# A change to a kernel

A Trainium2 kernel in Tile. Each change is traced through the code before it is run; then its result is given, and at the end why.

## The inputs

From the reference program:

~~~python
D_MODEL = 1024
BATCH = 1
SEQ = 128
DEPTH = 2
DEC_BATCH = 1
DEC_SEQ = 512
PAST_LEN = 128
GRID_W = 64
D_MIX = D_MODEL
W_SSM = D_MIX // 4
W_SWA = D_MIX // 4
W_AX = D_MIX // 4
W_FNET = D_MIX - W_SSM - W_SWA - W_AX
HEAD_DIM = 64
N_Q_HEADS = W_SWA // HEAD_DIM
N_KV_HEADS = 2
Q_PER_KV = N_Q_HEADS // N_KV_HEADS
KV_W = N_KV_HEADS * HEAD_DIM
SSM_GROUP = 16
N_SSM_GROUPS = W_SSM // SSM_GROUP
SSM_STATE = 64
WINDOW = 128
Q_BLOCK = 128
ROPE_BASE = 10000.0
D_FF = 2816
N_MOD = 9
EPS = 1e-6
P_IN = W_SSM + W_SWA + 2 * KV_W + W_AX + 2 * KV_W + W_FNET
kernel_name = "hybrid_diffusion_parallel_heads_step"
~~~

The reference program's inputs, by name, type and shape:

~~~text
x_prompt: float32 [1, 128, 1024]
x_sample: float32 [1, 512, 1024]
cache_swa_kv: float32 [1, 2, 2, 128, 2, 64]
cache_axial_kv: float32 [1, 2, 2, 128, 2, 64]
state_ssm: float32 [1, 2, 2, 16, 64, 2]
c: float32 [1, 1024]
c_ctx: float32 [1024]
w_mod: float32 [2, 1024, 9216]
b_mod: float32 [2, 9216]
norm_ffn1: float32 [2, 1024]
norm_mix: float32 [2, 1024]
norm_ffn2: float32 [2, 1024]
ffn1_w_gate: float32 [2, 1024, 2816]
ffn1_w_up: float32 [2, 1024, 2816]
ffn1_w_down: float32 [2, 2816, 1024]
ffn2_w_gate: float32 [2, 1024, 2816]
ffn2_w_up: float32 [2, 1024, 2816]
ffn2_w_down: float32 [2, 2816, 1024]
w_in: float32 [2, 1024, 1536]
w_out: float32 [2, 1024, 1024]
ssm_lambda_re: float32 [2, 2, 16, 64]
ssm_lambda_im: float32 [2, 2, 16, 64]
ssm_b_re: float32 [2, 2, 16, 64, 16]
ssm_b_im: float32 [2, 2, 16, 64, 16]
ssm_c_re: float32 [2, 2, 16, 16, 64]
ssm_c_im: float32 [2, 2, 16, 16, 64]
ssm_log_dt: float32 [2, 2, 16]
ssm_d: float32 [2, 256]
ssm_w_glu: float32 [2, 256, 256]
ssm_b_glu: float32 [2, 256]
swa_sink: float32 [2, 4]
ax_q_norm: float32 [2, 64]
ax_k_norm: float32 [2, 64]
fnet_w: float32 [2, 256, 256]
fnet_b: float32 [2, 256]
final_norm: float32 [1024]
~~~

## The kernel

This version passes the check below. Parts that the changes do not touch are left out, as marked.

~~~python
import math
from contextlib import ExitStack
from itertools import chain
import numpy as np
import concourse.bass as bass
import concourse.tile as tile
from concourse import mybir
F32 = mybir.dt.float32
F32R = mybir.dt.float32r
BF16 = mybir.dt.bfloat16
AF = mybir.ActivationFunctionType
OP = mybir.AluOpType
AX = mybir.AxisListType
P = 128
D = 1024
DB = 8
NCTX = 128
NLAT = 512
NTOK = 640
# ... lines 20 to 24 left out
RING = 6
RING_A = 2
HALVES = ((0, 256), (256, 384))
CHUNKS = ((0, 4), (4, 6), (10, 6), (16, 6))
CHUNKS4 = ((0, 4), (4, 4), (8, 2), (10, 4), (14, 4), (18, 4))
T_SUM = 2300
T_BC = 3900
LEAD = 2
# ... lines 33 to 38 stand in the diff
E_F32 = float(np.float32(math.e))
E_DELTA = math.e / E_F32 - 1.0
MAGIC = 12582912.0
def _consts():
# ... lines 43 to 58 left out
    cl, sl = dft(512, 258)
    c["k_dftl"] = np.stack([cl, sl]).reshape(2, 4, 128, 258).transpose(2, 0, 1, 3).copy()
# ... lines 61 to 64 left out
    c["k_dfth"] = ch.reshape(2, 2, 128, 256).transpose(2, 0, 1, 3).copy()
    inv = np.float32(10000.0) ** (-np.arange(16, dtype=np.float32) / np.float32(16))
    rows = np.repeat(np.arange(8), 64).astype(np.float32)
    cols = np.tile(np.arange(64), 8).astype(np.float32)
    a = np.concatenate([rows[:, None] * inv, cols[:, None] * inv], axis=-1).astype(np.float32)
# ... lines 70 to 74 left out
class Net:
    def __init__(self, tc, a, depth=DEPTH, dump=None):
# ... lines 77 to 83 left out
        self.wq = []
        self.raw = {}
        self.ready = {}
        self.i_use = 0
        self.i_prep = 0
        self.slabs = []
        self.i_load = 0
        self.slab_left = {}
        self.side = []
        self.job = None
        self.job_ns = 0
        self.chunks = CHUNKS
        self.limit = 0
        self.seg = []
        self.mseq = [(l, gi, k) for l in range(depth) for gi in range(9) for k in range(DB)]
        self.m_load = 0
        self.m_use = 0
        self.mslab = {}
        self.mod_bufs = 4
# ... lines 103 to 108 left out
    def pool(self, name, bufs=1, **kw):
        return self.es.enter_context(self.tc.tile_pool(name=name, bufs=bufs, reuse_waits="tile", **kw))
    def b(self, shape, dt=F32, name="b"):
        return self.ps.tile(shape, dt, tag="b", bufs=4, name=name)
    def d2(self, name="d2"):
        return self.ps.tile([P, 2, 512], F32, tag="d", bufs=2, name=name)
    def t(self, n=384, name="t", dt=F32):
        return self.tmp.tile([P, n], dt, tag="t", bufs=5, name=name)
    def evac(self, out, in_):
        self.n_act ^= 1
        if self.n_act:
            self.nc.scalar.activation(out, in_, AF.Copy)
        else:
            self.nc.vector.tensor_copy(out, in_)
    def add_slab(self, src, pieces):
        sid = len(self.slabs)
        self.slabs.append(src)
        self.slab_left[sid] = len(pieces)
        for f in pieces:
            self.wq.append((sid, f))
    def load_upto(self, n):
# ... lines 130 to 136 stand in the diff
            v = t[:, 0:n_el]
            if len(shape) == 3:
                v = v.rearrange("p (k n) -> p k n", k=shape[1])
# ... lines 140 to 146 stand in the diff
        while self.i_prep < min(n, len(self.wq), self.limit):
            sid, f = self.wq[self.i_prep]
# ... lines 149 to 155 stand in the diff
            lo = pool.tile([P, 1024], F32R, tag=f"l{sl}", name="wlo")
            hv = hi[:, 0:k * w].rearrange("p (k n) -> p k n", k=k)
            lv = lo[:, 0:k * w].rearrange("p (k n) -> p k n", k=k)
            self.nc.scalar.activation(hv, v, AF.Copy)
            self.nc.vector.tensor_tensor(lv, v, hv, op=OP.subtract)
            self.ready[self.i_prep] = (hv, lv)
            self.slab_left[sid] -= 1
            if self.slab_left[sid] == 0:
                self.raw.pop(sid)
            self.load_upto(sid + self.raw_bufs)
            self.i_prep += 1
    def w(self, ahead=2):
        i = self.i_use
        self.i_use += 1
        self.prep_to(i + 1 + ahead)
        return self.ready.pop(i)
    def later(self, ns, f):
        self.side.append([ns, f])
    def tick(self, ns):
# ... lines 175 to 180 left out
        if self.job is not None:
            self.job_ns -= ns
            if self.job_ns <= 0:
                self.job_ns = 2500
                if next(self.job, "end") == "end":
# ... lines 186 to 198 left out
    def mm3(self, out, pairs):
        n = len(pairs)
        for i, (wh, wl, xh, xl) in enumerate(pairs):
            self.nc.tensor.matmul(out, wh, xh, start=(i == 0), stop=False)
            self.nc.tensor.matmul(out, wh, xl, start=False, stop=False)
            self.nc.tensor.matmul(out, wl, xh, start=False, stop=(i == n - 1))
        w = out.shape[-1]
        self.tick(n * 3 * (w * 0.417 + 2.5))
    def setup(self):
# ... lines 208 to 211 left out
        self.rawp = self.pool("rawp", bufs=3)
        self.raw_bufs = 3
        self.ps = self.pool("ps", space=bass.MemoryType.PSUM)
# ... lines 215 to 230 left out
        V = self.t(P, "V")
# ... lines 232 to 234 left out
        def rows(key, src, n):
            nonlocal r
            nc.sync.dma_start(out=V[r:r + n, :], in_=src)
            self.vrow[key] = r
            r += n
# ... lines 240 to 249 left out
        pv = self.b([P, 4, P], name="pv")
# ... lines 251 to 257 left out
        self.cs = per.tile([P, DB, 32], F32, name="cs")
# ... lines 259 to 267 left out
        self.G = {}
# ... lines 269 to 301 left out
    def mod_to(self, n, ns=None):
# ... lines 303 to 308 left out
        while self.m_use < n:
            self.mod_step()
    def mod_fin(self, l, gi, ev):
# ... lines 312 to 315 left out
        src = pt.rearrange("p s (t m) -> p t s m", t=4)
        dst = self.modT[l][:, gi * 8:gi * 8 + 8, :].rearrange("p (t s) v -> p t s v", t=4)
        bias = self.bmod[:, l, gi * 8:gi * 8 + 8].rearrange("p (t s) -> p t s", t=4)
        for v in range(2):
            nc.vector.tensor_tensor(dst[:, :, :, v], src[:, :, :, v], bias, op=OP.add)
        self.mod_done(l, gi)
    def mod_done(self, l, gi):
        nc = self.nc
        m = self.modT[l]
        def make_a(j, nm):
            A = self.per.tile([P, DB, 2], F32, name=f"A{j}", tag=f"A{j}", bufs=2)
# ... lines 327 to 329 left out
            nc.vector.scalar_tensor_tensor(A, sc, 1.0, nv[:, :, None].to_broadcast([P, DB, 2]),
                                           op0=OP.add, op1=OP.mult)
            self.A[l, j] = A
        def make_g(j, f):
            G = self.per.tile([P, DB, 2], F32, name=f"G{j}", tag=f"G{j}", bufs=2)
            nc.vector.tensor_scalar(G, m[:, 8 * (3 * j + 2):8 * (3 * j + 3), :], f, None, op0=OP.mult)
            self.G[l, j] = G
# ... lines 337 to 341 left out
    def load_x(self):
        nc, a = self.nc, self.a
        self.rs_tok = self.per.tile([P, 5], F32, name="rs_in", tag="rst", bufs=2)
# ... lines 345 to 351 stand in the diff
            c0 = (i * P) - HALVES[half][0]
            for q in range(2):
                pt = self.b([P, 4, P], name="xT")
                for s in range(4):
                    nc.tensor.transpose(pt[:, s, :], xt[:, (4 * q + s) * P:(4 * q + s + 1) * P], self.ident)
                self.evac(self.hT[half][:, 4 * q:4 * q + 4, c0:c0 + P], pt)
        self.rstd_from(ss, 0, 5)
    def rstd_from(self, ss, c0, n):
        nc = self.nc
        ms = self.per.tile([P, 5], F32, name="ms", tag="ms", bufs=2)
        nc.vector.tensor_scalar(ms[:, 0:n], ss[:, c0:c0 + n], 1.0 / D, EPS, op0=OP.mult, op1=OP.add)
        nc.gpsimd.tensor_tensor(self.rs_tok[:, c0:c0 + n], ms[:, 0:n], self.mhalf.to_broadcast([P, n]), op=OP.pow)
    def norm_bc(self, half):
        nc = self.nc
        c0, w = HALVES[half]
        n = w // P
        dg = self.t(w, "diag")
        for i in range(n):
            nc.vector.tensor_scalar(dg[:, i * P:(i + 1) * P], self.ident, self.rs_tok[:, c0 // P + i:c0 // P + i + 1],
# ... lines 371 to 376 left out
    def x_tiles(self, half):
        w = HALVES[half][1]
        return (self.xp.tile([P, DB, w], F32R, name=f"xh{half}", tag=f"xh{half}"),
                self.xp.tile([P, DB, w], F32R, name=f"xl{half}", tag=f"xl{half}"))
    def x_prep(self, half, l, j, rb):
        nc = self.nc
        c0, w = HALVES[half]
        xh, xl = self.x_tiles(half)
        A = self.A[l, j]
        B = self.modT[l][:, 24 * j:24 * j + 8, :]
        parts = ((0, 128, 0), (128, 256, 1)) if half == 0 else ((0, 384, 1),)
        for k in range(DB):
# ... lines 389 to 411 left out
    def sq_sum(self, half):
        nc = self.nc
        c0, w = HALVES[half]
# ... lines 415 to 422 left out
    def residual(self, half, k, y, G):
        nc = self.nc
        parts = ((0, 128, 0), (128, 256, 1)) if half == 0 else ((0, 384, 1),)
        for s, e, v in parts:
            h = self.hT[half][:, k, s:e]
            nc.vector.scalar_tensor_tensor(h, y[:, s:e], G[:, k, v:v + 1], h, op0=OP.mult, op1=OP.add)
# ... lines 429 to 435 left out
    def ffn_specs(self, l, nm, chunks):
        a = self.a
        wg, wu, wd = a[f"{nm}_w_gate"][l], a[f"{nm}_w_up"][l], a[f"{nm}_w_down"][l]
        def slab(w, f0, n):
            src = w[:, f0 * P:(f0 + n) * P].rearrange("(k p) f -> p k f", p=P)
            return src, [P, DB, n * P]
        sl = {}
        for c0, n in chunks:
# ... lines 444 to 451 left out
            for dp in range(4):
                src = wd[c0 * P:(c0 + n) * P, dp * 256:(dp + 1) * 256].rearrange("(f p) d -> p f d", p=P)
                self.add_slab((src, [P, n, 256]), [(lambda v: v[:, :, 0:P]), (lambda v: v[:, :, P:2 * P])])
    def ffn(self, l, j, nxt, chunks):
        nc = self.nc
        hps = ExitStack()
        hp = hps.enter_context(self.tc.tile_pool(name="hp", bufs=1, reuse_waits="tile"))
        nf = max(n for _, n in chunks)
        for ci, (c0, n) in enumerate(chunks):
            hh = [hp.tile([P, nf, w], F32R, name=f"hh{i}", tag=f"hh{i}") for i, (_, w) in enumerate(HALVES)]
            hl = [hp.tile([P, nf, w], F32R, name=f"hl{i}", tag=f"hl{i}") for i, (_, w) in enumerate(HALVES)]
            def gate_up(f, half, wts):
                w = HALVES[half][1]
# ... lines 465 to 470 left out
                xh, xl = self.x[half]
                for o, (wh, wl) in ((g, wts[0]), (u, wts[1])):
                    self.mm3(o, [(wh[:, k, :], wl[:, k, :], xh[:, k, :], xl[:, k, :]) for k in range(DB)])
# ... lines 474 to 477 left out
                nc.scalar.activation(hh[half][:, f, :], hx[:, 0:w], AF.Copy)
                nc.vector.tensor_tensor(hl[half][:, f, :], hx[:, 0:w], hh[half][:, f, :], op=OP.subtract)
            lead = LEAD if ci == 0 else 1
            f = 0
            while f < n:
                grp = [f + i for i in range(lead if f == 0 else 1)]
                wts = {}
                for half in range(2):
                    for ff in grp:
                        if half == 0:
                            wts[ff] = [self.w(self.ahead), self.w(self.ahead)]
# ... lines 489 to 504 stand in the diff
    def open_modp(self, bufs):
        self.mod_bufs = bufs
        self.e_mod, self.modp = self.open_pool("modp")
    def ssm_tables(self, pro, l):
        nc, a = self.nc, self.a
        V, G, A = nc.vector, nc.gpsimd, nc.scalar
        N = NG
        R = 2 * NG
        lamn = self.t(P, "lamn")
        for ri, nm in enumerate(("ssm_lambda_re", "ssm_lambda_im")):
            nc.sync.dma_start(out=lamn[ri * NG:(ri + 1) * NG, 0:P].rearrange("g (d p) -> g d p", d=2),
                              in_=a[nm][l].rearrange("d g p -> g d p"))
        ldt = pro.tile([P, NG], F32, name="ldt")
        s = a["ssm_log_dt"]
        for d in range(2):
# ... lines 520 to 528 stand in the diff
        for ri, nm in enumerate(("ssm_c_re", "ssm_c_im")):
            for gh in range(2):
                nc.sync.dma_start(out=cnv[:, ri, gh, :].rearrange("q (d p) -> q d p", d=2),
# ... lines 532 to 541 left out
        yield
        pl = self.b([P, 512], name="pl")
        nc.tensor.transpose(pl[:, 0:R], lamn[0:R, 0:P], self.ident[0:R, 0:R])
# ... lines 545 to 551 stand in the diff
        A.activation(bT.rearrange("p c r -> p (c r)"), pb, AF.Copy)
        cT = pro.tile([P, 2, NG, 16], F32, name="cT")
        pc = self.b([P, 4, P], name="pc")
        for ri in range(2):
            for gh in range(2):
                nc.tensor.transpose(pc[:, 2 * ri + gh, :], cnv[:, ri, gh, :], self.ident)
        A.activation(cT.rearrange("p r g c -> p (r g c)"), pc.rearrange("p a b -> p (a b)"), AF.Copy)
        cnt = [0]
        def T():
            cnt[0] += 1
            return pro.tile([P, NG], F32, name=f"z{cnt[0]}")
# ... lines 563 to 572 left out
        def pow_e(x):
            G.tensor_tensor(zp, self.ecol.to_broadcast([P, N]), x, op=OP.pow)
# ... lines 575 to 578 left out
        yield
# ... lines 580 to 586 left out
        c1 = 1.5703125
# ... lines 588 to 599 left out
        cs = ts(T(), r2, 2.443315711809948e-05, -1.388731625493765e-03, OP.mult, OP.add)
# ... lines 601 to 618 left out
        cv = tt(m3, m3, m2, OP.add)
# ... lines 620 to 677 left out
        for ri in range(2):
# ... lines 679 to 705 left out
        for qd in range(4):
# ... lines 707 to 750 left out
            for t in range(4):
                src = zs[32 * t:32 * t + 16, 0:240]
                src = bass.AP(tensor=src.tensor, offset=src.offset + 112, ap=[list(src.ap[0]), [-16, 8], [1, P]])
# ... lines 754 to 761 left out
        for c0 in (256, 768):
# ... lines 763 to 765 left out
    def proj_tile(self, ti, ws, kper, n, evac, between=None):
        nc = self.nc
        half = 0 if ti < 2 else 1
        c0 = ti * P - HALVES[half][0]
        if self.x[half] is None:
            self.flush()
        xh, xl = self.x[half]
        ps = self.b([P, 512], name="pj")
# ... lines 774 to 782 left out
    def proj_u(self, l):
# ... lines 784 to 788 left out
        for half, (c0, w) in enumerate(HALVES):
            if self.x[half] is None:
                self.flush()
            xh, xl = self.x[half]
# ... lines 793 to 801 left out
            if half == 1:
# ... lines 803 to 805 left out
                self.U = self.pp.tile([P, NG, NCK], F32, name="U", tag="U")
# ... lines 807 to 809 left out
    def proj(self, c, ti, ws):
        def evac(ps):
            self.evac(self.Pt[c][:, ti, 0:256].rearrange("p (g k d) -> p k g d", g=2, k=2),
                      ps[:, 0:256].rearrange("p (k g d) -> p k g d", g=2, k=2))
            self.evac(self.Pt[c][:, ti, 256:512], ps[:, 256:512])
        self.proj_tile(ti, ws, 2, 512, evac)
    def ssm_init(self, l):
# ... lines 817 to 822 left out
        for ri in range(2):
            nc.tensor.transpose(pz[:, ri * NG:(ri + 1) * NG], snv[:, :, ri], self.ident[0:NG, 0:NG])
        ee = self.pp.tile([P, NSLOT, 2, NG], F32, name="ee", tag="ee")
        self.ee = ee
# ... lines 827 to 832 left out
    def ssm_e(self, l):
        nc = self.nc
        ee, U = self.ee, self.U
# ... lines 836 to 857 left out
    def ssm_scan(self, l):
        ee = self.ee
        w = self.wscan[l]
        eng = self.nc.gpsimd
        for s in range(1, 65):
            if s <= 16:
                x, pv, n = ee[:, s:s + 18:17], ee[:, s - 1:s + 17:17], 2
            else:
                x, pv, n = ee[:, 17 + s:18 + s], ee[:, 16 + s:17 + s], 1
# ... lines 867 to 873 left out
    def ssm_y(self, l, mx):
        nc, a = self.nc, self.a
        ee = self.ee
        wg = mx.tile([P, 2, 256], F32, name="wg", tag="wg")
# ... lines 878 to 883 left out
        sx = mx.tile([P, 2, NG, NCK], F32, name="Sx", tag="sx")
# ... lines 885 to 898 left out
        for ri in range(2):
# ... lines 900 to 941 left out
        yield
        yield
        r0 = self.vrow["b_glu"] + 2 * l
        hb = self.per.tile([P, 2], F32, name="hb", tag="hb", bufs=2)
        nc.vector.tensor_scalar(hb, self.vec[:, r0:r0 + 2], 0.5, None, op0=OP.mult)
        for m in range(2):
            for half, (c0, w) in enumerate(HALVES):
                pz = self.b([P, 512], name="pz")
                for blk in range(2):
                    nc.tensor.matmul(pz[:, 0:w], wg[:, blk, m * P:(m + 1) * P], gl[:, blk, c0:c0 + w],
# ... lines 952 to 954 left out
                t2 = self.t(w, "gy")
                nc.vector.tensor_scalar(t2[:, 0:w], gl[:, m, c0:c0 + w], 0.5, None, op0=OP.mult)
                nc.vector.scalar_tensor_tensor(t1[:, 0:w], t1[:, 0:w], 1.0, t2[:, 0:w], op0=OP.add, op1=OP.mult)
                self.split(t1[:, 0:w], m, c0, w)
                yield
    def merged_tiles(self):
        self.mg = [self.x_tiles(h) for h in range(2)]
    def split(self, src, blk, c0, w, bias=None):
        nc = self.nc
        for half, (h0, hw) in enumerate(HALVES):
            s, e = max(c0, h0), min(c0 + w, h0 + hw)
            if s >= e:
                continue
            hi = self.mg[half][0][:, blk, s - h0:e - h0]
            lo = self.mg[half][1][:, blk, s - h0:e - h0]
            v = src[:, s - c0:e - c0]
            if bias is None:
                nc.scalar.activation(hi, v, AF.Copy)
                nc.vector.tensor_tensor(lo, v, hi, op=OP.subtract)
# ... lines 974 to 994 stand in the diff
            for cb in range(2):
                ps = self.b([P, 512], name="f1")
                c = slice(cb * P, (cb + 1) * P)
                nc.tensor.matmul(ps[:, 0:66], u[:, 0, c], dc[:, cs, :], start=True, stop=True)
                for kb in range(4):
                    nc.tensor.matmul(ps[:, 66:FC], u[:, 1 + kb, c], dl[:, cs, kb, :], start=(kb == 0), stop=(kb == 3))
                self.evac(ab[:, cs, cb, :], ps[:, 0:FC])
                yield
        f = mx.tile([P, 2, NTOK], F32, name="ff", tag="ff")
        for mb in range(2):
            pq = []
            for cs in (1, 0):
                ps = self.b([P, 512], name="f2")
                for cb in range(2):
                    nc.tensor.matmul(ps[:, 0:FC], dh[:, cs, cb, mb * P:(mb + 1) * P], ab[:, cs, cb, :],
                                     start=(cb == 0), stop=(cb == 1))
                pq.append(ps)
            q = self.t(FC, "fq")
            nc.scalar.activation(q[:, 0:FC], pq[0][:, 0:FC], AF.Copy)
            p = pq[1]
            fm = f[:, mb]
            nc.vector.tensor_tensor(fm[:, 0:65], p[:, 0:65], q[:, 0:65], op=OP.subtract)
            nc.vector.tensor_tensor(fm[:, 65:128], p[:, 63:0:-1], q[:, 63:0:-1], op=OP.add)
            nc.vector.tensor_tensor(fm[:, 128:385], p[:, 66:323], q[:, 66:323], op=OP.subtract)
            nc.vector.tensor_tensor(fm[:, 385:640], p[:, 321:66:-1], q[:, 321:66:-1], op=OP.add)
            yield
        r0 = self.vrow["fnet_b"] + 2 * l
        for nb in range(2):
            for half, (c0, w) in enumerate(HALVES):
                ps = self.b([P, 512], name="f3")
                for mb in range(2):
                    nc.tensor.matmul(ps[:, 0:w], fw[:, mb, nb * P:(nb + 1) * P], f[:, mb, c0:c0 + w],
                                     start=(mb == 0), stop=(mb == 1))
                self.split(ps[:, 0:w], 6 + nb, c0, w, bias=self.vec[:, r0 + nb:r0 + nb + 1])
                yield
    def rope_tile(self, X, qr, ti):
# ... lines 1031 to 1049 left out
    def ax_norm(self, l):
        nc, a = self.nc, self.a
        gn = self.tmp.tile([P, 6, 64], F32, name="gn", tag="sq1", bufs=1)
        for h0, n, nm in ((0, 4, "ax_q_norm"), (4, 2, "ax_k_norm")):
            s = a[nm]
            nc.sync.dma_start(out=gn[:, h0:h0 + n, :],
                              in_=bass.AP(tensor=s.tensor, offset=s.offset + l * 64, ap=[[0, P], [0, n], [1, 64]]))
        ss = self.axss
        X = self.Pt[2]
        nc.vector.tensor_scalar(ss, ss, 1.0 / 64.0, EPS, op0=OP.mult, op1=OP.add)
        sv = ss.rearrange("p t h -> p (t h)")
        nc.gpsimd.tensor_tensor(sv, sv, self.mhalf.to_broadcast([P, 30]), op=OP.pow)
        yield
        yield
        for ti in range(5):
            x = X[:, ti, 0:384].rearrange("p (h d) -> p h d", d=64)
            nc.vector.tensor_tensor(x, x, ss[:, ti, :, None].to_broadcast([P, 6, 64]), op=OP.mult)
            nc.vector.tensor_tensor(x, x, gn, op=OP.mult)
            if ti == 0:
                self.kv_out(X, "new_axial_kv", l)
            else:
                self.rope_tile(X, self.qr[1], ti - 1)
            yield
# ... lines 1073 to 1078 left out
        v = self.pp.tile([P, P], F32, name="cv", tag=tag)
# ... lines 1080 to 1085 left out
    def qk_T(self, X, qr, ck, qt):
        nc = self.nc
        qv = X[:, :, 0:256].rearrange("p t (g x) -> p t g x", g=2)
        qw = qr.rearrange("p t (g x) -> p t g x", g=2)
        def put(i, srcs):
            pt = self.b([P, 4, P], name="qkT")
            for n, s in enumerate(srcs):
                nc.tensor.transpose(pt[:, n, :], s, self.ident)
            self.evac(qt[i].rearrange("p a b -> p (a b)"), pt.rearrange("p a b -> p (a b)"))
        put(0, [qw[:, t, 0] for t in range(4)])
        yield
        put(2, [X[:, 1 + t, 256:384] for t in range(4)])
        yield
        put(5, [qv[:, 0, 0], qv[:, 0, 1], X[:, 0, 256:384], ck])
        yield
        put(3, [qv[:, 1 + t, 0] for t in range(4)])
        yield
        put(1, [qw[:, t, 1] for t in range(4)])
        yield
        put(4, [qv[:, 1 + t, 1] for t in range(4)])
        yield
    def att_ctx(self, X, qt, blk0, mx, sink=None):
        nc = self.nc
        S = self.d2("Sc")[:, :, 0:256].rearrange("p k (g x) -> p k g x", g=2)
        for kv in range(2):
            pr = slice(kv * 64, kv * 64 + 64)
            for g in range(2):
                nc.tensor.matmul(S[:, kv, g, :], qt[5][pr, g, :], qt[5][pr, 2, :], start=True, stop=True)
        st = mx.tile([P, 4, 4], F32, name="stc", tag="stc", bufs=2)
        m, nb, su, es = (st[:, i, :] for i in range(4))
        nc.vector.tensor_reduce(m.rearrange("p (k g) -> p k g", k=2), S, axis=AX.X, op=OP.max)
        if sink is not None:
            nc.vector.tensor_tensor(m, m, sink[1], op=OP.max)
        nc.vector.tensor_scalar(nb, m, -0.125, None, op0=OP.mult)
        ex = self.t(512, "exc")
        for h in range(4):
            nc.scalar.activation(ex[:, h * P:(h + 1) * P], S[:, h // 2, h % 2, :], AF.Exp, bias=nb[:, h:h + 1],
                                 scale=0.125, accum_out=su[:, h:h + 1])
        if sink is not None:
            nc.vector.tensor_tensor(es, sink[0], nb, op=OP.add)
            nc.scalar.activation(es, es, AF.Exp)
        yield
        if sink is not None:
            nc.vector.tensor_tensor(su, su, es, op=OP.add)
        nc.vector.reciprocal(su, su)
        exv = ex.rearrange("p (h k) -> p h k", h=4)
        nc.vector.tensor_tensor(exv, exv, su[:, :, None].to_broadcast([P, 4, P]), op=OP.mult)
        yield
        T = self.b([P, 4, P], name="Tc")
        for h in range(4):
            nc.tensor.transpose(T[:, h, :], exv[:, h, :], self.ident)
        pc = self.t(512, "ptc")
        self.evac(pc, T.rearrange("p a b -> p (a b)"))
        yield
        O = self.b([P, 2, P], name="Oc")
        for kv in range(2):
            for g in range(2):
                h = 2 * kv + g
                nc.tensor.matmul(O[64 * g:64 * g + 64, kv, :], X[:, 0, 384 + kv * 64:448 + kv * 64],
                                 pc[:, h * P:(h + 1) * P], start=True, stop=True, skip_group_check=True)
        for kv in range(2):
            self.split(O[:, kv, :], blk0 + kv, 0, P)
# ... lines 1148 to 1158 stand in the diff
                k0, k1 = max(qb - 1, 0), min(qb + 1, 3)
                n = k1 - k0 + 1
                masks = [(0, 0)] if qb > 0 else []
                if qb < 3:
                    masks.append((n - 1, 1))
                nc.tensor.matmul(S[:, 0:n * P], qt[g][pr, qb, :],
                                 qt[2][pr, k0:k1 + 1, :].rearrange("p a b -> p (a b)"),
                                 start=True, stop=False, skip_group_check=True)
                for i, (sl, w) in enumerate(masks):
                    nc.tensor.matmul(S[:, sl * P:(sl + 1) * P], self.identb, self.mask[:, w, :],
                                     start=False, stop=(i == len(masks) - 1), skip_group_check=True)
            else:
                k0, n = 0, 4
                nc.tensor.matmul(S[:, 0:512], qt[g][pr, qb, :],
                                 qt[2][pr].rearrange("p a b -> p (a b)"), start=True, stop=True)
            nc.tensor.matmul(S[:, n * P:(n + 1) * P], qt[3 + g][pr, qb, :], qt[5][pr, 3, :],
                             start=True, stop=True, skip_group_check=True)
            W = (n + 1) * P
            st = mx.tile([P, 4], F32, name="st", tag="st", bufs=6)
            m, nb, su, es = (st[:, i:i + 1] for i in range(4))
            nc.vector.tensor_reduce(m, S[:, 0:W], axis=AX.X, op=OP.max)
            h = 2 * kv + g
            if sink is not None:
                nc.vector.tensor_scalar(nb, m, sink[1][:, h:h + 1], -0.125, op0=OP.max, op1=OP.mult)
            else:
                nc.vector.tensor_scalar(nb, m, -0.125, None, op0=OP.mult)
            ex = exs()
            nc.scalar.activation(ex[:, 0:W], S[:, 0:W], AF.Exp, bias=nb, scale=0.125, accum_out=su)
            if sink is not None:
                nc.scalar.activation(es, sink[0][:, h:h + 1], AF.Exp, bias=nb)
            state[u] = (S, ex, su, es, k0, n)
        def mid(u):
            S, ex, su, es, k0, n = state[u]
            if sink is not None:
                nc.vector.tensor_tensor(su, su, es, op=OP.add)
            nc.vector.reciprocal(su, su)
# ... lines 1195 to 1229 stand in the diff
            yield "two" if i >= 1 else "one"
# ... lines 1231 to 1237 stand in the diff
            if i < len(units):
                mid(units[i])
# ... lines 1240 to 1254 stand in the diff
        first = DB if nxt is None else 4
        if nxt is not None:
            self.sq_start()
        db = 0
        while db < first:
            k = lead if db == 0 else 1
            wds = [self.w(self.ahead) for _ in range(k)]
            for half in range(2):
                for i in range(k):
                    one(db + i, half, wds[i])
            db += k
        if nxt is None:
            return
        wds = [self.w(0) for _ in range(4)]
        for db in range(4):
            one(4 + db, 0, wds[db])
            self.prep_to(self.i_use + min(db, 2))
        self.x = [None, None]
        self.finish_half(0, nxt[0], nxt[1])
        for db in range(4):
            one(4 + db, 1, wds[db])
        self.finish_half(1, nxt[0], nxt[1])
    def sinks(self, l):
        nc = self.nc
        sk = self.pp.tile([P, 2, 4], F32, name="sink", tag="sink", bufs=1)
# ... lines 1280 to 1283 left out
    def mixer(self, l):
        nc = self.nc
        e_pp, self.pp = self.open_pool("pp", side="right")
        pp = self.pp
        self.Pt = [pp.tile([P, 5, 256 if c == 0 else 512], F32, name=f"P{c}", tag=f"P{c}") for c in range(3)]
        self.proj_u(l)
        sink = self.sinks(l)
        cvs, cks = self.cache_v("cache_swa_kv", l, "cv0"), self.cache_k("cache_swa_kv", l, "ck0")
        cva, cka = self.cache_v("cache_axial_kv", l, "cv1"), self.cache_k("cache_axial_kv", l, "ck1")
        ws = [self.w(0) for _ in range(4)]
        for ti in range(5):
            self.proj(1, ti, ws)
            self.prep_to(self.i_use + min(ti, 2))
            if ti == 0:
                self.ssm_init(l)
# ... lines 1299 to 1307 stand in the diff
            if ti < 4:
                self.rope_tile(self.Pt[1], self.qr[0], ti)
# ... lines 1310 to 1371 stand in the diff
            for g in list(live):
                if next(g, "end") == "end":
                    live.remove(g)
    def output(self):
# ... lines 1376 to 1378 left out
        for half in range(2):
            for k in range(DB):
                h = self.hT[half][:, k, :]
                if k % 2:
                    nc.vector.tensor_scalar(h, h, self.vec[:, r0 + k:r0 + k + 1], None, op0=OP.mult)
                else:
                    nc.scalar.activation(h, h, AF.Copy, scale=self.vec[:, r0 + k:r0 + k + 1])
# ... lines 1386 to 1392 stand in the diff
                    nc.tensor.transpose(pt[:, s, :], self.hT[half][:, 4 * q + s, c0:c0 + P], self.ident)
                dst = o[:, q * 512:(q + 1) * 512]
                if q:
# ... lines 1396 to 1401 left out
def build(tc, a, depth=DEPTH):
    n = Net(tc, a, depth)
    nc = n.nc
    with tc.manual_schedule():
        n.setup()
        dr = n.pool("dr", space=bass.MemoryType.DRAM)
        n.tabe = [dr.tile([P, NG, 256], F32, name=f"tabe{l}") for l in range(depth)]
        n.tabm = [dr.tile([P, NG, 384], F32, name=f"tabm{l}") for l in range(depth)]
        n.ud = [dr.tile([P, NG, NCK], F32, name=f"ud{l}") for l in range(depth)]
        for l in range(depth):
            n.ffn_specs(l, "ffn1", CHUNKS4 if l == 0 else CHUNKS)
            n.proj_specs(l)
            n.seg.append(len(n.wq))
            n.out_specs(l)
            n.ffn_specs(l, "ffn2", CHUNKS4 if l + 1 < depth else CHUNKS)
        n.seg.append(1 << 30)
        n.limit = n.seg[0]
        n.open_ring_a()
        n.open_ring_b()
        n.open_modp(8)
        n.load_x()
        for _ in range(16):
            n.mod_step()
        rb = [n.norm_bc(h) for h in range(2)]
        n.flush()
        n.prep_to(2)
# ... lines 1428 to 1430 left out
        for l in range(depth):
            last = l + 1 == depth
            for j in (0, 2):
                tab = 0 if l == 0 and j == 0 else (l + 1 if j == 2 and not last else None)
                chunks = CHUNKS if tab is None else CHUNKS4
                n.open_modp(2)
                if tab is not None:
                    e_pro, pro = n.open_pool("pro")
                    n.job = n.ssm_tables(pro, tab)
# ... lines 1440 to 1444 left out
                n.ffn(l, j, (l, 1) if j == 0 else ((None, None) if last else (l + 1, 0)), chunks)
                n.mod_to(n.m_limit)
                n.run_job()
                if tab is not None:
# ... lines 1449 to 1478 left out
~~~

## The check

Each version is built for the chip and then run in the instruction-level simulator with its race detector on. The run must end, and the outputs must be finite and agree with the reference within bounds. A version can fail by a data race, a semaphore race, a deadlock, NaN or inf, wrong values, a read of memory that it has not written, or a refusal by the build. The simulator fills memory that was never written with NaN and refuses most reads of bytes that still belong to an earlier tile. Tile gives a tile its slot at its first write; tiles of one tag take their slots in the order in which the code first writes them, while other ready work may be reordered; a deadlock over slots is found when the kernel is built. The race detector takes semaphore waits and drains, with what follows from them, as order. Queue order serves between TensorE's matmuls and transposes, except in the row-tile case below; on another engine it does not order a compute instruction's write after an earlier compute instruction's read, whatever the distance. It also counts as data races, when nothing orders them, two engines on one PSUM bank and 32-partition quadrant, reads included; two matmuls from different row tiles of one tiling mode into one bank and quadrant; and two Pool instructions in which different Q7 cores both read or both write the same 16 partitions, the cores being counted from each operand's start partition. A wait on an engine's compute instruction covers its earlier compute instructions. Most reads of SBUF or PSUM bytes last written under another tensor's name are refused, padding included.

## Change 1, to the kernel above

~~~diff
--- before.py
+++ after.py
@@ -33,6 +33,9 @@
 NG = 16
 NCK = 80
 FC = 324
+RAW = 2064
+OUT1 = (6, 7, 0, 1, 2, 3)
+OUT2 = (4, 5)
 SLOT_CTX = 0
 SLOT_LAT = 17
 NSLOT = 82
@@ -130,7 +133,7 @@
         while self.i_load < min(n, len(self.slabs)):
             s = self.i_load
             srcs, shape = self.slabs[s]
-            t = self.rawp.tile([P, 2048], F32, tag="raw", name="raw")
+            t = self.rawp.tile([P, RAW], F32, tag="raw", name="raw")
             n_el = 1
             for x in shape[1:]:
                 n_el *= x
@@ -140,7 +143,7 @@
             if not isinstance(srcs, list):
                 srcs = [(srcs, slice(None))]
             for src, sl in srcs:
-                self.nc.sync.dma_start(out=v[:, :, sl], in_=src)
+                self.nc.sync.dma_start(out=v[:, sl], in_=src)
             self.raw[s] = v
             self.i_load += 1
     def prep_to(self, n):
@@ -149,7 +152,7 @@
             self.load_upto(sid + 1)
             v = f(self.raw[sid])
             k, w = v.shape[1], v.shape[2]
-            sl = self.i_ring % RING
+            sl = self.i_ring % self.ring_n
             self.i_ring += 1
             pool = self.ring_a if sl < RING_A else self.ring_b
             hi = pool.tile([P, 1024], F32R, tag=f"h{sl}", name="whi")
@@ -345,7 +348,7 @@
         ss = self.per.tile([P, 5], F32, name="ss_in", tag="ss", bufs=2)
         for i in range(5):
             src = a["x_prompt"][0] if i == 0 else a["x_sample"][0, (i - 1) * P:i * P, :]
-            xt = self.rawp.tile([P, 2048], F32, tag="raw", name="xin")
+            xt = self.rawp.tile([P, RAW], F32, tag="raw", name="xin")
             nc.sync.dma_start(out=xt[:, 0:D], in_=src)
             nc.scalar.activation(xt[:, D:2 * D], xt[:, 0:D], AF.Square, accum_out=ss[:, i:i + 1])
             half = 0 if i < 2 else 1
@@ -489,16 +492,17 @@
                         gate_up(ff, half, wts[ff])
                 f += len(grp)
             last = ci == len(chunks) - 1
-            self.res_phase(n, [(hh[i], hl[i]) for i in range(2)], range(n), (l, j), nxt if last else None)
+            self.res_phase(n, [(hh[i], hl[i]) for i in range(2)], [(f, f) for f in range(n)], (l, j), nxt if last else None)
         hps.close()
     def open_pool(self, name, **kw):
         e = ExitStack()
         return e, e.enter_context(self.tc.tile_pool(name=name, bufs=1, reuse_waits="tile", **kw))
     def open_ring_a(self):
         self.e_ra, self.ring_a = self.open_pool("ra")
-        self.i_ring = 0
+        self.i_ring, self.ring_n = 0, RING_A
     def open_ring_b(self):
         self.e_rb, self.ring_b = self.open_pool("rb")
+        self.i_ring, self.ring_n = RING_A, RING
     def close_ring(self):
         self.e_rb.close()
         self.e_ra.close()
@@ -520,9 +524,9 @@
             nc.sync.dma_start(out=ldt[64 * d:64 * d + 64],
                               in_=bass.AP(tensor=s.tensor, offset=s.offset + l * 2 * NG + d * NG,
                                           ap=[[0, 64], [1, NG]]))
-        bn = self.rawp.tile([P, 2048], F32, tag="raw", name="bn")
+        bn = self.rawp.tile([P, RAW], F32, tag="raw", name="bn")
         for ri, nm in enumerate(("ssm_b_re", "ssm_b_im")):
-            nc.sync.dma_start(out=bn[ri * NG:(ri + 1) * NG, :].rearrange("g (d x) -> g d x", d=2),
+            nc.sync.dma_start(out=bn[ri * NG:(ri + 1) * NG, 0:2048].rearrange("g (d x) -> g d x", d=2),
                               in_=a[nm][l].rearrange("d g p c -> g d (p c)"))
         cn = self.t(512, "cn")
         cnv = cn.rearrange("p (r h x) -> p r h x", r=2, h=2)
@@ -545,7 +549,7 @@
         lam = pro.tile([P, 2, NG], F32, name="lamT")
         V.tensor_copy(lam.rearrange("p r g -> p (r g)"), pl[:, 0:R])
         pb = self.b([P, 512], name="pb")
-        bnv = bn[0:R, :].rearrange("q (x c) -> q x c", c=16)
+        bnv = bn[0:R, 0:2048].rearrange("q (x c) -> q x c", c=16)
         for c in range(16):
             nc.tensor.transpose(pb[:, c * R:(c + 1) * R], bnv[:, :, c], self.ident[0:R, 0:R])
         bT = pro.tile([P, 16, R], F32, name="bT", tag="rt")
@@ -974,21 +978,21 @@
             else:
                 nc.scalar.activation(hi, v, AF.Identity, bias=bias)
                 nc.vector.scalar_tensor_tensor(lo, v, bias, hi, op0=OP.add, op1=OP.subtract)
-    def fnet_load(self, l, mx):
+    def fnet_load(self, l):
         nc, a = self.nc, self.a
-        big = mx.tile([P, 3088], F32, name="fc", tag="fc")
-        sm = mx.tile([P, 660], F32, name="fs", tag="fs")
-        self.f_dl = big[:, 0:2064].rearrange("p (s k n) -> p s k n", s=2, k=4)
-        self.f_dh = big[:, 2064:3088].rearrange("p (s k n) -> p s k n", s=2, k=2)
+        dl = self.rawp.tile([P, RAW], F32, tag="raw", name="dl")
+        sm = self.pp.tile([P, 644], F32, name="fs", tag="fs")
+        self.f_dl = dl.rearrange("p (s k n) -> p s k n", s=2, k=4)
         self.f_dc = sm[:, 0:132].rearrange("p (s n) -> p s n", s=2)
         self.f_w = sm[:, 132:644].rearrange("p (k n) -> p k n", k=2)
         nc.sync.dma_start(out=self.f_dl, in_=a["k_dftl"])
         nc.sync.dma_start(out=self.f_dc, in_=a["k_dftc"])
-        nc.sync.dma_start(out=self.f_dh, in_=a["k_dfth"])
         nc.sync.dma_start(out=self.f_w, in_=a["fnet_w"][l].rearrange("(k p) n -> p k n", p=P))
     def fnet(self, l, mx):
         nc, a = self.nc, self.a
-        dl, dh, dc, fw = self.f_dl, self.f_dh, self.f_dc, self.f_w
+        dl, dc, fw = self.f_dl, self.f_dc, self.f_w
+        dh = mx.tile([P, 2, 2, 256], F32, name="fd", tag="fd")
+        nc.sync.dma_start(out=dh, in_=a["k_dfth"])
         ab = mx.tile([P, 2, 2, FC], F32, name="ab", tag="ab")
         u = self.Pt[0]
         for cs in range(2):
@@ -1148,11 +1152,10 @@
         yield
     def att(self, X, qt, blk0, mx, cv, PT, exs, sink=None, band=False):
         nc = self.nc
-        units = [(kv, qh, ql, g) for kv in range(2) for qh in range(2) for ql in range(2) for g in range(2)]
+        units = [(kv, qb, g) for kv in range(2) for qb in range(4) for g in range(2)]
         state = {}
         def front(u):
-            kv, qh, ql, g = u
-            qb = 2 * qh + ql
+            kv, qb, g = u
             pr = slice(kv * 64, kv * 64 + 64)
             S = self.b([P, 512], name="Sb") if band else self.d2("S").rearrange("p a b -> p (a b)")
             if band:
@@ -1195,35 +1198,26 @@
             W = (n + 1) * P
             nc.vector.tensor_scalar(ex[:, 0:W], ex[:, 0:W], su, None, op0=OP.mult)
         def back(u):
-            kv, qh, ql, g = u
+            kv, qb, g = u
             S, ex, su, es, k0, n = state.pop(u)
             for i in range(n + 1):
                 nc.tensor.transpose(S[:, i * P:(i + 1) * P], ex[:, i * P:(i + 1) * P], self.ident)
             Sv = S[:, 0:(n + 1) * P].rearrange("p (a b) -> p a b", b=P)
-            cs = slice(ql * P, ql * P + P)
             if band:
-                self.evac(PT[g][:, k0:k0 + n, cs], Sv[:, 0:n])
-                self.evac(PT[g][:, 4, cs], Sv[:, n])
+                self.evac(PT[:, g, k0:k0 + n], Sv[:, 0:n])
+                self.evac(PT[:, g, 4], Sv[:, n])
             else:
-                self.evac(PT[g][:, 0:5, cs], Sv)
-        def pv(kv, qh):
+                self.evac(PT[:, g], Sv)
+        def pv(kv, qb):
             O = self.b([P, 512], name="O")
             vs = slice(384 + kv * 64, 448 + kv * 64)
-            seq = [(cv[:, kv * 64:kv * 64 + 64], 4, 0, 256)]
-            for kb in range(4):
-                if band:
-                    q = [ql for ql in range(2) if abs(2 * qh + ql - kb) <= 1]
-                    if not q:
-                        continue
-                    c0, c1 = q[0] * P, (q[-1] + 1) * P
-                else:
-                    c0, c1 = 0, 256
-                seq.append((X[:, 1 + kb, vs], kb, c0, c1))
-            for i, (v, kb, c0, c1) in enumerate(seq):
+            seq = [(cv[:, kv * 64:kv * 64 + 64], 4)]
+            seq += [(X[:, 1 + kb, vs], kb) for kb in range(4) if not band or abs(qb - kb) <= 1]
+            for i, (v, kb) in enumerate(seq):
                 for g in range(2):
-                    nc.tensor.matmul(O[64 * g:64 * g + 64, c0:c1], v, PT[g][:, kb, c0:c1],
+                    nc.tensor.matmul(O[64 * g:64 * g + 64, 0:P], v, PT[:, g, kb, :],
                                      start=(i == 0), stop=(i == len(seq) - 1), skip_group_check=True)
-            self.split(O[:, 0:256], blk0 + kv, P + qh * 256, 256)
+            self.split(O[:, 0:P], blk0 + kv, P + qb * P, P)
         for i in range(len(units) + 1):
             if i < len(units):
                 front(units[i])
@@ -1231,7 +1225,7 @@
             if i >= 1:
                 u = units[i - 1]
                 back(u)
-                if u[2:] == (1, 1):
+                if u[2] == 1:
                     yield "one"
                     pv(u[0], u[1])
             yield "one"
@@ -1240,15 +1234,37 @@
             yield "one"
     def out_specs(self, l):
         w = self.a["w_out"][l]
-        for dp in range(4):
-            src = w[:, dp * 256:(dp + 1) * 256].rearrange("(f p) d -> p f d", p=P)
-            self.add_slab((src, [P, 8, 256]), [(lambda v: v[:, :, 0:P]), (lambda v: v[:, :, P:2 * P])])
+        def rows(blocks, c0, n):
+            srcs, k = [], 0
+            while k < len(blocks):
+                e = k + 1
+                while e < len(blocks) and blocks[e] == blocks[e - 1] + 1:
+                    e += 1
+                src = w[blocks[k] * P:(blocks[e - 1] + 1) * P, c0:c0 + n].rearrange("(f p) d -> p f d", p=P)
+                srcs.append((src, slice(k, e)))
+                k = e
+            return srcs
+        for blocks in (OUT1, OUT2):
+            for dp in range(4):
+                self.add_slab((rows(blocks, dp * 256, 256), [P, len(blocks), 256]),
+                              [(lambda v: v[:, :, 0:P]), (lambda v: v[:, :, P:2 * P])])
+    def out1(self, l):
+        for db in range(DB):
+            wd = self.w(1)
+            for half in range(2):
+                w = HALVES[half][1]
+                y = self.b([P, 512], name="y1")
+                xh, xl = self.mg[half]
+                self.mm3(y[:, 0:w], [(wd[0][:, i, :], wd[1][:, i, :], xh[:, f, :], xl[:, f, :])
+                                     for i, f in enumerate(OUT1)])
+                self.residual(half, db, y, self.G[l, 1])
+                yield
     def res_phase(self, n, xs, order, G, nxt, lead=1):
         def one(db, half, wd):
             w = HALVES[half][1]
             y = self.b([P, 512], name="y")
             xh, xl = xs[half]
-            self.mm3(y[:, 0:w], [(wd[0][:, f, :], wd[1][:, f, :], xh[:, f, :], xl[:, f, :]) for f in order])
+            self.mm3(y[:, 0:w], [(wd[0][:, f, :], wd[1][:, f, :], xh[:, g, :], xl[:, g, :]) for f, g in order])
             self.residual(half, db, y, self.G[G])
             if nxt is not None:
                 self.sq_add(half, db)
@@ -1299,9 +1315,10 @@
                 self.ssm_e(l)
                 self.ssm_scan(l)
         self.kv_out(self.Pt[1], "new_swa_kv", l)
-        qrt = self.rawp.tile([P, 2048], F32, tag="raw", name="qr").rearrange("p (s t x) -> p s t x", s=2, t=4)
+        qrt = self.rawp.tile([P, RAW], F32, tag="raw", name="qr")[:, 0:2048].rearrange("p (s t x) -> p s t x", s=2, t=4)
         self.qr = [qrt[:, 0], qrt[:, 1]]
         ws = [self.w(0) for _ in range(4)]
+        self.fnet_load(l)
         for ti in range(5):
             self.proj(2, ti, ws)
             self.ax_sq(ti)
@@ -1310,62 +1327,58 @@
         self.close_ring()
         self.merged_tiles()
         e_mx, mx = self.open_pool("mx", side="right")
-        self.fnet_load(l, mx)
-        gens = [self.ssm_y(l, mx), self.fnet(l, mx), self.ax_norm(l)]
-        self.weave(gens)
-        fcq = mx.tile([P, 6, 4, P], F32, name="fcq", tag="fc")
-        qs = [fcq[:, i] for i in range(6)]
-        p0 = pp.tile([P, 2, 4, P], F32, name="qa0", tag="P0")
-        qa = [p0[:, 0], p0[:, 1]] + [pp.tile([P, 4, P], F32, name="qa2", tag="tab", bufs=2) for _ in range(2)]
-        qa.append(mx.tile([P, 4, P], F32, name="qa4", tag="fs"))
-        qa.append(mx.tile([P, 4, P], F32, name="qa5", tag="wg"))
-        pts = pp.tile([P, 2, 5, 256], F32, name="pts", tag="ee")
-        pta = mx.tile([P, 2, 5, 256], F32, name="pta", tag="sx")
-        pool_ex = [pp.tile([P, 2, NTOK], F32, name="ex0", tag="U"), mx.tile([P, 2, 648], F32, name="ex1", tag="ab"),
-                   mx.tile([P, 2, NTOK], F32, name="ex2", tag="ff")]
-        cnt = [0, 0]
-        def ex_s():
-            cnt[0] += 1
-            i = cnt[0] % 3
-            return pool_ex[i // 2][:, i % 2]
-        def ex_a():
-            cnt[1] += 1
-            i = 3 + cnt[1] % 3
-            return pool_ex[i // 2][:, i % 2]
         self.open_ring_a()
         self.limit = self.seg[l + 1]
+        self.weave([self.fnet(l, mx), self.ax_norm(l)])
+        fd = mx.tile([P, 2, 4, P], F32, name="qs0", tag="fd")
+        fq = mx.tile([P, 2, 4, P], F32, name="qs1", tag="fq")
+        p0 = pp.tile([P, 2, 4, P], F32, name="qs2", tag="P0")
+        qs = [t[:, i] for t in (p0, fd, fq) for i in range(2)]
         for _ in self.qk_T(self.Pt[1], self.qr[0], cks, qs):
             pass
-        ga = self.att(self.Pt[1], qs, 2, mx, cvs, [pts[:, 0], pts[:, 1]], ex_s, sink, True)
-        gt = self.qk_T(self.Pt[2], self.qr[1], cka, qa)
-        for _ in gt:
-            next(ga, None)
-        gb = self.att(self.Pt[2], qa, 4, mx, cva, [pta[:, 0], pta[:, 1]], ex_a)
-        gc = chain(self.att_ctx(self.Pt[1], qs, 2, mx, sink), self.att_ctx(self.Pt[2], qa, 4, mx))
-        step, wait = 0, 0
-        live = {0: ga, 1: gb}
-        while live:
-            calm = True
-            for i in list(live):
-                r = next(live[i], "end")
-                if r == "end":
-                    del live[i]
-                calm = calm and r != "two"
+        pts = mx.tile([P, 2, 5, P], F32, name="pts", tag="ff")
+        exs = mx.tile([P, 2, 648], F32, name="exs", tag="ab")
+        ga = self.att(self.Pt[1], qs, 2, mx, cvs, pts, self.ring2(exs), sink, True)
+        gc = self.att_ctx(self.Pt[1], qs, 2, mx, sink)
+        gy = self.ssm_y(l, mx)
+        step = 0
+        for r in ga:
             step += 1
-            wait += 1
-            if calm and wait >= 4:
-                wait = 0
+            if step % 3 == 1:
+                next(gy, None)
+            if step > 40 and step % 3 == 0:
                 next(gc, None)
-            if step == 30:
-                self.prep_to(self.i_use + 1)
-            if step == 40:
-                self.prep_to(self.i_use + 2)
-        for _ in gc:
+        for _ in chain(gc, gy):
+            pass
+        sx = mx.tile([P, 5, 4, P], F32, name="qa0", tag="sx")
+        wg = mx.tile([P, 4, P], F32, name="qa1", tag="wg")
+        qa = [sx[:, i] for i in range(5)] + [wg]
+        pta = pp.tile([P, 2, 5, P], F32, name="pta", tag="ee")
+        exa = pp.tile([P, 2, NTOK], F32, name="exa", tag="U")
+        go = self.out1(l)
+        for _ in self.qk_T(self.Pt[2], self.qr[1], cka, qa):
+            pass
+        gb = self.att(self.Pt[2], qa, 4, mx, cva, pta, self.ring2(exa))
+        gd = self.att_ctx(self.Pt[2], qa, 4, mx)
+        step = 0
+        for r in gb:
+            step += 1
+            if step % 3 == 1:
+                next(go, None)
+            if step > 8 and step % 6 == 0:
+                next(gd, None)
+        for _ in chain(gd, go):
             pass
         e_mx.close()
         e_pp.close()
         self.open_ring_b()
-        self.res_phase(8, self.mg, (0, 1, 2, 3, 6, 7, 4, 5), (l, 1), (l, 2), lead=2)
+        self.res_phase(len(OUT2), self.mg, list(enumerate(OUT2)), (l, 1), (l, 2), lead=2)
+    def ring2(self, t):
+        state = [0]
+        def f():
+            state[0] ^= 1
+            return t[:, state[0]]
+        return f
     def weave(self, gens):
         live = list(gens)
         while live:
@@ -1386,7 +1399,7 @@
         for i in range(5):
             half = 0 if i < 2 else 1
             c0 = (i * P) - HALVES[half][0]
-            o = self.rawp.tile([P, 2048], F32, tag="raw", name="yo")
+            o = self.rawp.tile([P, RAW], F32, tag="raw", name="yo")
             for q in range(2):
                 pt = self.b([P, 4, P], name="yT")
                 for s in range(4):
~~~

### Trace

1. The hunks in order.
 - Constants: RAW=2064, OUT1 of six blocks, OUT2=(4,5).
 - `load_upto`: raw tile 2064 wide; DMA target `v[:, sl]` instead of `v[:, :, sl]`.
 - `prep_to`: slot is `i_ring % self.ring_n`.
 - `load_x`, `output`, `ssm_tables`, `qrt`: RAW-wide raw tiles with narrowed views.
 - `ffn`: order becomes pairs `(f, f)`.
 - Ring opening: A sets (0, RING_A), B sets (RING_A, RING).
 - `fnet_load`: dl in a raw slot, sm in pp tag "fs", dh moved to mx tag "fd".
 - `att`: units per 128-query block, PT is one tile [P,2,5,128].
 - `out_specs`: eight slabs; new `out1`; `res_phase` takes index pairs.
 - `mixer`: ring A opened early, attention phases serialised, tag reuse rearranged.

2. `v[:, sl]` slices dim 1 of [P, k, n]. The list form before sliced the last dim: `v[:, :, sl]`. Any list passed before would come from `ffn_specs` lines 444 to 451 or `proj_specs`, left out of the print and unchanged. Is a list used there? `slab(w, f0, n)` returns `(src, [P, DB, n*P])`, a single source per slab. For `proj_specs` the P_IN columns may need several sources (q, k, v of one branch are contiguous in P_IN). The list form was in the passing code, and its only printed users are now `out_specs`. `out_specs` formerly passed one source, so an earlier user existed or the form was a leftover. `ffn_specs` printed down piece is a single source. If `proj_specs` passed column lists, slice(0,256) would run past dim 1 of size 8. That line is left out; the printed lines do not decide it.

3. Raw slab sizes: OUT1 [P,6,256] = 1536, OUT2 [P,2,256] = 512, ≤2064. `rows(OUT1)`: k=0, blocks 6,7 → slice(0,2), rows 768:1024; then blocks 0..3 → slice(2,6), rows 0:512. OUT1 index i matches block f=OUT1[i]: i=0 →6, i=2→0. `out1` enumerates the same. OUT2: rows 512:768, slice(0,2). `list(enumerate(OUT2))` = [(0,4),(1,5)], and `wd[:, f]`, `xh[:, g]` agree. Each block 0..7 is summed once, and both phases apply G[l,1] to their own part: the residual is linear, so the sum is complete.

4. Piece counts: 8 slabs × 2 = 16 pieces. `out1` consumes 8, `res_phase` 4+4 with nxt set: lead 2, db 0..3 takes four, then four more. 16 in all. Is `self.seg` consistent? seg[l] is appended before `out_specs`, so out pieces lie after limit seg[l], and `limit = seg[l+1]` is set just after `open_ring_a`. Order of slabs: four OUT1 slabs, then OUT2, matching use.

5. Ring order with ring_n. At the start, `open_ring_a` gives (0,2), `open_ring_b` gives (2,6). With i_ring starting at 2: slots 2,3,4,5,0,1. Slots 0,1 use ring_a, others ring_b. In the mixer, after `close_ring` and `open_ring_a`, only A is open until `open_ring_b`: slots 0,1,0,1. `out1` uses `self.w(1)`: use i, prep to i+2, so two pieces live: i and i+1. Piece i+1 goes in the slot of i-1. The readers of i-1, the matmuls of both halves, are written in earlier steps, since `w(1)` for i comes after both halves of i-1. No slot deadlock.

6. After `out1` uses all 8, i_use=+8 and prep reached piece 9: at db=7, prep_to(i+2) with i=7 → 9 pieces, so piece 8 is prepared in slot 8%2=0 while piece 7 sits in slot 1. Then `open_ring_b` sets i_ring=2. `res_phase` lead 2 calls `self.w(self.ahead)`: ready[8] in slot 0. Piece 9 goes to slot 2, 10→3, 11→4, 12→5, 13→0. With ahead about 2: using 8,9 preps to 9+1+2=12, pieces 9..11. Then db 2 uses 10, preps 12 (slot 5); db 3 uses 11, preps 13 (slot 0, held piece 8, finished). Then `[self.w(0) for _ in range(4)]` uses 12..15: prep 14→slot 1, 15→slot 2, whose piece 9 is finished. Live: 5,0,1,2. The `prep_to(i_use+min(db,2))` calls prep 16 at db=1 in slot 3 and 17 at db=2 in slot 4; free. Sound.

7. Raw slots: bufs 3. `slab_left` pops, and `load_upto(sid+raw_bufs)` loads three slabs ahead. The qr tile takes one raw slot and now dl takes another. `qrt` is first written by rope DMA in left-out lines or `rope_tile`; before `fnet_load`, `ws` consumes four proj pieces. Each prep calls `load_upto(sid+3)`, and this is not bounded by `limit`: slabs sid+1, sid+2 are loaded ahead. Finishing the last proj slab, S, calls `load_upto(S+3)`: slabs S+1, S+2 are loaded, in raw slots. That is emitted within the four `self.w(0)`.

8. Does dl in a raw slot deadlock? Write order of tag raw: ..., S-1, S, S+1, S+2 around qrt and dl. Last proj(2) pieces: two slabs, S-1 and S, if two pieces per slab. qrt = `rope_tile` product, written for swa at ti where `rope_tile(self.Pt[1], self.qr[0], ti)` occurs, that is after `ws`. Within `ws`: pieces of S end, load S+1, S+2. Then dl's write follows: raw order S, S+1, S+2, and qrt and dl. Tile qrt is written after S+1 and S+2 are issued; with three slots, holders are S+1, S+2, qrt, and dl would need the slot of S+1 to free. Slab S+1 is freed by its preps, which come only after `self.limit = seg[l+1]`, in `out1`, later than `fnet`.9. Numbers for that, with `self.raw_bufs = 3` as printed. On the last piece of S, `slab_left` reaches 0 and `load_upto(S+3)` runs while `i_load < S+3`. `load_upto` is bounded by `len(self.slabs)` only, not by `self.limit`. So raw slots hold S+1, S+2 and one free (S's). Correction to step 8's order: the `tile()` call for qr gives no slot. The first write of dl is the DMA in `self.fnet_load(l)`, right after `ws`; qr is first written in `rope_tile(self.Pt[1], self.qr[0], ti)` inside the loop. dl takes S's slot, and qr is the fourth claimant.

10. Who frees a slot for qr? dl is last read by the "f1" matmuls in `fnet`, run by `self.weave([self.fnet(l, mx), self.ax_norm(l)])` after the loop. If qr got dl's slot it would wait for PE work that code places after the rope. But slots of one tag go round in first-write order, or to any free one; either way the rope write on its engine precedes fnet's evacuations and adds, and `ax_norm`'s own work. PE's f1 matmuls read `self.Pt[0]` and dl, but sit behind all five `proj(2, ti)` tiles and share PSUM tag "b" (bufs 4) with them, whose evacuations run on ScalarE and VectorE. The rope sits among the latter, and `with tc.manual_schedule()` makes each engine issue its instructions in the order written. `self.qr` is written for ti<4 before the later evacuations; a rope op blocked in the queue holds `proj(2, 1..4)` evacuations behind it, so `ps` tiles fill and f1 never starts. S+1 is freed only by preps in `out1`, after all attention. Both routes close a cycle.

11. Did the earlier version avoid it? There the claimants were S+1, S+2 and qr, exactly three, with dl in mx tag "fc". The count was full and the change adds a fourth. Could a left-out line lower `raw_bufs` in the mixer? None is printed; the verdict rests on 3.

12. Remaining places. PT writes: band evacuates `PT[:, g, k0:k0+n]`, and pv reads kb with |qb−kb|≤1, the same blocks plus 4. pv is called after g=1's back; the PT WAR is tracked by Tile. O rows 64g in columns 0:128, two column tiles, same row rows: legal. `exs` is 648 wide, view ≤640. dh [P,2,2,256] reads `dh[:, cs, cb, ...]` as before. qs1 uses a new tag "fq", and qs0 tag "fd" after dh's last read. The `split` of OUT1's blocks precedes `go`: blocks 2,3 by ga and gc, 0,1 by gy, 6,7 by fnet, all finished before out1's first `next`.

13. Forecast: arithmetic and indices look coherent. The open risk of step 2 (column lists) is not decidable. The fault met first is the raw tag: two prefetched output slabs, dl and qr on three slots, with no release before the rope write. The expected end is a slot deadlock found at build.

Verdict before the run: it deadlocks (chance of passing: 27 in 100).

### Result

The version deadlocked.

~~~text
DeadlockException: Deadlock detected!
Tile qr_6599 (needed by I-6651, InstTensorTensor from kernel.py::1044) is waiting for a slot of tag 'raw' of pool 'rawp' (bufs=3); all of that tag's slots are held by dl_6611, raw_6509, raw_6604.
Tile f1_6806 (needed by I-6807, InstMatmult from kernel.py::1002) is waiting for a slot of tag 'b' of pool 'ps' (bufs=4); all of that tag's slots are held by pj_6653, pj_6689, pj_6725, pj_6761.
If the tiles on a line above must be live at the same time, raise bufs= for their tag or give some of them another tag.
  line 1488, in kernel: with tile.TileContext(nc) as tc:
~~~

## Trying a fix

Steps 8 to 10 found this: qr_6599 is refused a raw slot by dl_6611, raw_6509 and raw_6604, and f1_6806 waits behind four pj tiles. The repair tried here drops one claimant; withholding the second output slab keeps dl in rawp and costs no space.

~~~diff
--- before.py
+++ after.py
@@ -1318,5 +1318,7 @@
         qrt = self.rawp.tile([P, RAW], F32, tag="raw", name="qr")[:, 0:2048].rearrange("p (s t x) -> p s t x", s=2, t=4)
         self.qr = [qrt[:, 0], qrt[:, 1]]
+        self.raw_bufs = 2
         ws = [self.w(0) for _ in range(4)]
+        self.raw_bufs = 3
         self.fnet_load(l)
         for ti in range(5):
~~~

Finishing the last projection slab now calls `load_upto(sid + 2)`, so one output slab, dl and qr share three slots. The second output slab loads only in `out1`, after the last reads of dl and qr. No tile grows. The remaining risk is a hidden fault in `ssm_y`, whose left-out lines now run beside `ga`: a PSUM tile held too long, or a read of P0 after its reuse. Chance of passing: 66 in 100.

The patched version passed the check.

The pass confirms that three claimants fit: one output slab, dl and qr. It shows no fault in the left-out `ssm_y` lines, on which the forecast's risk was a guess; the patched version was not run on a chip. The patch cures the fault and gives up the second output slab's early load. Giving dl its own tag would also take one claimant off `raw`, if SBUF has room for it; that was not run.

## Why change 1 failed

The deciding rule, one slot per live tile of a tag, is in the message. Before the change the DFT table lived in `mx` under tag "fc", so two prefetched slabs and `qr` exactly filled the `raw` tag. `load_upto` is bounded by `len(self.slabs)` but not by `self.limit`, so stopping the piece preparations does not by itself keep output slabs out.

On a chip. The build stops while the instructions are being ordered, so no program exists and nothing reaches a chip.

The trace in hindsight. The cause was reached: steps 9 and 10 decided it. Step 7's "loads three slabs ahead" is false: `load_upto(sid + 3)` reaches sid+1 and sid+2, two ahead, as the same step then says. Step 8's "holders are S+1, S+2, qrt" is false; step 9 corrects it. Step 9 ties the load of S+2 to the last piece of S, and step 7 to finishing S; that is false, since the call stands outside the `if` on `slab_left` and runs already after the first piece of S. The holders are the same. Step 7's "That is emitted within the four `self.w(0)`" and step 8's "Within `ws`" are false for S+1: in the message raw_6509 is numbered below qr_6599, whose `tile()` call stands before `ws`, so that slab was loaded earlier, and only raw_6604 comes from `ws`. Step 10's "after all attention" is false: `out1` starts at step 1 of the axial loop, after the first attention. The engine of the rope and the piece counts of projection slabs rested on left-out lines, as did `self.ahead` in step 6; the message gives the rope as an InstTensorTensor but names no engine. Step 2's doubt over `v[:, sl]` is settled: the patched version keeps it and passes.

To carry over. When a tile moves into a tag shared with a prefetch ring, count every tile live at each first write, including slabs loaded past the use limit. If they outnumber the slots, check that a holder can be released without work queued behind the waiting instruction.
